# Reordering of the mixer tail against the output projection's operand split: tensor, scalar and vector programs of `outward`

A Trainium2 kernel in raw Bass, reviewed for correctness before it was run.

## The reference

~~~python
import math
import jax
import jax.numpy as jnp
from jax import lax
import numpy as np
D_MODEL = 1024
BATCH = 1
SEQ = 1024
DEPTH = 1
DEC_BATCH = 8
DEC_SEQ = 4
PAST_LEN = 1024
PAGE_SIZE = 128
HEAD_DIM = 64
N_HEADS_A = D_MODEL // HEAD_DIM
D_ATTN = N_HEADS_A * HEAD_DIM
DILATED_BRANCHES = ((128, 1), (512, 4), (2048, 16))
MAX_WINDOW = max(w for w, _ in DILATED_BRANCHES)
BLK = 128
ATTN_SCALE = HEAD_DIM ** -0.5
N_BUCKETS = 32
MAX_EXACT = N_BUCKETS // 2
MAX_DISTANCE = MAX_WINDOW
SSM_HEAD_DIM = 64
N_HEADS_S = D_MODEL // SSM_HEAD_DIM
D_SSM = N_HEADS_S * SSM_HEAD_DIM
SSM_GROUPS = 2
D_STATE = 128
CONV_WIDTH = 4
CONV_DIM = D_SSM + 2 * SSM_GROUPS * D_STATE
SSD_CHUNK = 128
D_MIX = D_ATTN + D_SSM
D_IN_PROJ = 3 * D_ATTN + D_SSM + CONV_DIM + N_HEADS_S
D_FF = 4 * D_MODEL
EPS = 1e-6
kernel_name = 'hymba_dilated_ssd_decoder_step'
def rmsnorm(x, g):
    xf = x.astype(jnp.float32)
    y = xf * lax.rsqrt(jnp.mean(xf * xf, axis=-1, keepdims=True) + EPS)
    return (y * g.astype(jnp.float32)).astype(x.dtype)
def t5_bucket(dist):
    small = dist < MAX_EXACT
    df = jnp.maximum(dist, 1).astype(jnp.float32)
    large = MAX_EXACT + (jnp.log(df / MAX_EXACT) / math.log(MAX_DISTANCE / MAX_EXACT)
                         * (N_BUCKETS - MAX_EXACT)).astype(jnp.int32)
    return jnp.where(small, dist, jnp.minimum(large, N_BUCKETS - 1))
def project(x, norm_mix, w_in, q_norm, k_norm):
    b, t = x.shape[:2]
    p = rmsnorm(x, norm_mix) @ w_in
    q, k, v, z, xbc, dt_raw = jnp.split(
        p, [D_ATTN, 2 * D_ATTN, 3 * D_ATTN, 3 * D_ATTN + D_SSM, 3 * D_ATTN + D_SSM + CONV_DIM], axis=-1)
    q = rmsnorm(q.reshape(b, t, N_HEADS_A, HEAD_DIM), q_norm)
    k = rmsnorm(k.reshape(b, t, N_HEADS_A, HEAD_DIM), k_norm)
    v = v.reshape(b, t, N_HEADS_A, HEAD_DIM)
    return q, k, v, z, xbc, dt_raw
def dilated_branch_prompt(q, k, v, rel_bias, window, dil):
    b, s, h, dh = q.shape
    span = window // dil
    L = s // dil
    nb = -(-L // BLK)
    pad = nb * BLK - L
    def to_phase(t):
        return t.reshape(b, L, dil, h, dh).transpose(0, 2, 1, 3, 4).reshape(b * dil, L, h, dh)
    def key_blocks(t):
        tp = jnp.pad(to_phase(t), ((0, 0), (BLK, pad), (0, 0), (0, 0))).reshape(b * dil, nb + 1, BLK, h, dh)
        return jnp.concatenate([tp[:, :-1], tp[:, 1:]], axis=2)
    qb = jnp.pad(to_phase(q), ((0, 0), (0, pad), (0, 0), (0, 0))).reshape(b * dil, nb, BLK, h, dh)
    kb, vb = key_blocks(k), key_blocks(v)
    rel = jnp.arange(BLK)[:, None] + BLK - jnp.arange(2 * BLK)[None, :]
    band = (rel >= 0) & (rel <= span)
    not_pad = (jnp.arange(nb)[:, None, None] > 0) | (jnp.arange(2 * BLK)[None, None, :] >= BLK)
    valid = band[None] & not_pad
    bias = rel_bias[t5_bucket(jnp.clip(rel, 0, span) * dil)].astype(jnp.float32).transpose(2, 0, 1)
    logits = jnp.einsum('gnqhd,gnkhd->gnhqk', qb, kb, preferred_element_type=jnp.float32) * ATTN_SCALE
    logits = jnp.where(valid[None, :, None], logits + bias[None, None], -jnp.inf)
    m = jnp.max(logits, axis=-1, keepdims=True)
    pr = jnp.exp(logits - m)
    den = jnp.sum(pr, axis=-1)
    o = jnp.einsum('gnhqk,gnkhd->gnqhd', pr, vb.astype(jnp.float32)) / jnp.swapaxes(den, 2, 3)[..., None]
    lse = jnp.swapaxes(m[..., 0] + jnp.log(den), 2, 3)
    def from_phase(t):
        t = t.reshape(b * dil, nb * BLK, *t.shape[3:])[:, :L]
        return t.reshape(b, dil, L, *t.shape[2:]).swapaxes(1, 2).reshape(b, s, *t.shape[2:])
    return from_phase(o), from_phase(lse)
def dilated_branch_sample(q, k_all, v_all, rel_bias, window, dil):
    t = q.shape[1]
    n_past = k_all.shape[1] - t
    span = window // dil
    j = jnp.arange(span + 1)
    idx = n_past + jnp.arange(t)[:, None] - j[None, :] * dil
    valid = idx >= 0
    idx = jnp.maximum(idx, 0)
    kg = k_all[:, idx]
    vg = v_all[:, idx]
    bias = rel_bias[t5_bucket(j * dil)].astype(jnp.float32).T
    logits = jnp.einsum('bthd,btjhd->bthj', q, kg, preferred_element_type=jnp.float32) * ATTN_SCALE
    logits = jnp.where(valid[None, :, None, :], logits + bias[None, None], -jnp.inf)
    m = jnp.max(logits, axis=-1, keepdims=True)
    pr = jnp.exp(logits - m)
    den = jnp.sum(pr, axis=-1)
    o = jnp.einsum('bthj,btjhd->bthd', pr, vg.astype(jnp.float32)) / den[..., None]
    return o, m[..., 0] + jnp.log(den)
def merge_branches(branches):
    outs = jnp.stack([o for o, _ in branches])
    lse = jnp.stack([s for _, s in branches])
    w = jax.nn.softmax(lse, axis=0)
    return jnp.einsum('gbth,gbthd->bthd', w, outs)
def causal_conv(xbc, prior, conv_w, conv_b):
    t = xbc.shape[1]
    xpad = jnp.concatenate([prior, xbc], axis=1)
    out = sum(xpad[:, i:i + t] * conv_w[i] for i in range(CONV_WIDTH)) + conv_b
    return jax.nn.silu(out), xpad[:, t:]
def ssd(xh, dt, a, bm, cm, h0):
    b, s, nh, hp = xh.shape
    q = SSD_CHUNK if s % SSD_CHUNK == 0 else s
    nc = s // q
    g, r = SSM_GROUPS, nh // SSM_GROUPS
    xc = xh.astype(jnp.float32).reshape(b, nc, q, g, r, hp)
    dtc = dt.reshape(b, nc, q, g, r)
    bc = bm.astype(jnp.float32).reshape(b, nc, q, g, D_STATE)
    cc = cm.astype(jnp.float32).reshape(b, nc, q, g, D_STATE)
    cum = jnp.cumsum(dtc * a.reshape(g, r), axis=2)
    causal = jnp.tril(jnp.ones((q, q), bool))[None, None, :, :, None, None]
    seg = cum[:, :, :, None] - cum[:, :, None, :]
    decay = jnp.exp(jnp.where(causal, seg, -jnp.inf))
    cb = jnp.einsum('bcign,bcjgn->bcijg', cc, bc)
    y_diag = jnp.einsum('bcijgr,bcjgrp->bcigrp', cb[..., None] * decay * dtc[:, :, None], xc)
    to_end = jnp.exp(cum[:, :, -1:] - cum) * dtc
    states = jnp.einsum('bcjgn,bcjgr,bcjgrp->bcgrpn', bc, to_end, xc)
    chunk_decay = jnp.exp(cum[:, :, -1])
    def step(hc, inp):
        dec, st = inp
        return dec[..., None, None] * hc + st, hc
    h_last, h_prev = lax.scan(step, h0.astype(jnp.float32).reshape(b, g, r, hp, D_STATE),
                              (jnp.moveaxis(chunk_decay, 1, 0), jnp.moveaxis(states, 1, 0)))
    h_prev = jnp.moveaxis(h_prev, 0, 1)
    y_off = jnp.einsum('bcign,bcigr,bcgrpn->bcigrp', cc, jnp.exp(cum), h_prev)
    return (y_diag + y_off).reshape(b, s, nh, hp), h_last.reshape(b, nh, hp, D_STATE)
def ssm_mixer(z, xbc, dt_raw, conv_prior, h0, conv_w, conv_b, dt_bias, a_log, d_skip, ssm_norm):
    b, t = z.shape[:2]
    xc, conv_state = causal_conv(xbc, conv_prior, conv_w, conv_b)
    xs, bm, cm = jnp.split(xc, [D_SSM, D_SSM + SSM_GROUPS * D_STATE], axis=-1)
    xs = xs.reshape(b, t, N_HEADS_S, SSM_HEAD_DIM)
    bm = bm.reshape(b, t, SSM_GROUPS, D_STATE)
    cm = cm.reshape(b, t, SSM_GROUPS, D_STATE)
    dt = jax.nn.softplus(dt_raw.astype(jnp.float32) + dt_bias.astype(jnp.float32))
    a = -jnp.exp(a_log.astype(jnp.float32))
    y, h_last = ssd(xs, dt, a, bm, cm, h0)
    y = y + xs.astype(jnp.float32) * d_skip.astype(jnp.float32)[:, None]
    y = y.reshape(b, t, D_SSM) * jax.nn.silu(z.astype(jnp.float32))
    yg = y.reshape(b, t, SSM_GROUPS, D_SSM // SSM_GROUPS)
    yg = yg * lax.rsqrt(jnp.mean(yg * yg, axis=-1, keepdims=True) + EPS)
    y = yg.reshape(b, t, D_SSM) * ssm_norm.astype(jnp.float32)
    return y.astype(z.dtype), conv_state, h_last
def residual_out(x, attn_o, ssm_o, w_out, norm_ffn, w_up, w_down):
    h = x + jnp.concatenate([attn_o, ssm_o], axis=-1) @ w_out
    u = rmsnorm(h, norm_ffn) @ w_up
    return h + jnp.square(jax.nn.relu(u)) @ w_down
def setup_inputs(seed: int = 0) -> dict:
    key = jax.random.key(seed)
    ks = jax.random.split(key, 24)
    nrm = jax.random.normal
    win_buf = min(MAX_WINDOW, PAST_LEN)
    def gain(k, n):
        return 1.0 + 0.05 * nrm(k, (DEPTH, n), jnp.float32)
    dt0 = jnp.exp(jax.random.uniform(ks[12], (DEPTH, N_HEADS_S), jnp.float32, math.log(1e-3), math.log(1e-1)))
    return {
        'x_prompt': nrm(ks[0], (BATCH, SEQ, D_MODEL), jnp.float32),
        'x_sample': nrm(ks[1], (DEC_BATCH, DEC_SEQ, D_MODEL), jnp.float32),
        'cache_attn_k': nrm(ks[2], (DEPTH, DEC_BATCH, win_buf, N_HEADS_A, HEAD_DIM), jnp.float32),
        'cache_attn_v': nrm(ks[3], (DEPTH, DEC_BATCH, win_buf, N_HEADS_A, HEAD_DIM), jnp.float32),
        'state_conv': nrm(ks[4], (DEPTH, DEC_BATCH, CONV_WIDTH - 1, CONV_DIM), jnp.float32),
        'state_ssm': 0.1 * nrm(ks[5], (DEPTH, DEC_BATCH, N_HEADS_S, SSM_HEAD_DIM, D_STATE), jnp.float32),
        'norm_mix': gain(ks[6], D_MODEL),
        'w_in': nrm(ks[7], (DEPTH, D_MODEL, D_IN_PROJ), jnp.float32) * D_MODEL ** -0.5,
        'q_norm': gain(ks[8], HEAD_DIM),
        'k_norm': gain(ks[9], HEAD_DIM),
        'rel_bias': 0.5 * nrm(ks[10], (N_BUCKETS, N_HEADS_A), jnp.float32),
        'conv_w': nrm(ks[11], (DEPTH, CONV_WIDTH, CONV_DIM), jnp.float32) * CONV_WIDTH ** -0.5,
        'conv_b': 0.01 * nrm(ks[13], (DEPTH, CONV_DIM), jnp.float32),
        'dt_bias': dt0 + jnp.log(-jnp.expm1(-dt0)),
        'a_log': jnp.log(jax.random.uniform(ks[14], (DEPTH, N_HEADS_S), jnp.float32, 1.0, 16.0)),
        'd_skip': 1.0 + 0.1 * nrm(ks[15], (DEPTH, N_HEADS_S), jnp.float32),
        'ssm_norm': gain(ks[16], D_SSM),
        'w_out': nrm(ks[17], (DEPTH, D_MIX, D_MODEL), jnp.float32) * D_MIX ** -0.5,
        'norm_ffn': gain(ks[18], D_MODEL),
        'w_up': nrm(ks[19], (DEPTH, D_MODEL, D_FF), jnp.float32) * D_MODEL ** -0.5,
        'w_down': nrm(ks[20], (DEPTH, D_FF, D_MODEL), jnp.float32) * D_FF ** -0.5,
    }
def reference(x_prompt, x_sample, cache_attn_k, cache_attn_v, state_conv, state_ssm,
              norm_mix, w_in, q_norm, k_norm, rel_bias, conv_w, conv_b, dt_bias, a_log,
              d_skip, ssm_norm, w_out, norm_ffn, w_up, w_down):
    yp, ys = x_prompt, x_sample
    bp, sp = yp.shape[:2]
    bs, ts = ys.shape[:2]
    keep = min(MAX_WINDOW, sp)
    kp_rows, vp_rows, conv_p, ssm_p = [], [], [], []
    ks_rows, vs_rows, conv_s, ssm_s = [], [], [], []
    for l in range(DEPTH):
        ssm_params = (conv_w[l], conv_b[l], dt_bias[l], a_log[l], d_skip[l], ssm_norm[l])
        ffn_params = (w_out[l], norm_ffn[l], w_up[l], w_down[l])
        q, k, v, z, xbc, dt_raw = project(yp, norm_mix[l], w_in[l], q_norm[l], k_norm[l])
        attn = merge_branches([dilated_branch_prompt(q, k, v, rel_bias, w, d) for w, d in DILATED_BRANCHES])
        attn = attn.reshape(bp, sp, D_ATTN).astype(yp.dtype)
        conv0 = jnp.zeros((bp, CONV_WIDTH - 1, CONV_DIM), yp.dtype)
        h0 = jnp.zeros((bp, N_HEADS_S, SSM_HEAD_DIM, D_STATE), jnp.float32)
        ssm_o, cst, hst = ssm_mixer(z, xbc, dt_raw, conv0, h0, *ssm_params)
        kp_rows.append(k[:, sp - keep:])
        vp_rows.append(v[:, sp - keep:])
        conv_p.append(cst)
        ssm_p.append(hst.astype(yp.dtype))
        yp = residual_out(yp, attn, ssm_o, *ffn_params)
        qs, kn, vn, zs, xbcs, dts = project(ys, norm_mix[l], w_in[l], q_norm[l], k_norm[l])
        k_all = jnp.concatenate([cache_attn_k[l].astype(kn.dtype), kn], axis=1)
        v_all = jnp.concatenate([cache_attn_v[l].astype(vn.dtype), vn], axis=1)
        attn_s = merge_branches([dilated_branch_sample(qs, k_all, v_all, rel_bias, w, d) for w, d in DILATED_BRANCHES])
        attn_s = attn_s.reshape(bs, ts, D_ATTN).astype(ys.dtype)
        ssm_os, csts, hsts = ssm_mixer(zs, xbcs, dts, state_conv[l].astype(ys.dtype), state_ssm[l], *ssm_params)
        ks_rows.append(kn)
        vs_rows.append(vn)
        conv_s.append(csts)
        ssm_s.append(hsts.astype(state_ssm.dtype))
        ys = residual_out(ys, attn_s, ssm_os, *ffn_params)
    new_k_prompt = jnp.stack(kp_rows)
    new_v_prompt = jnp.stack(vp_rows)
    new_conv_prompt = jnp.stack(conv_p)
    new_ssm_prompt = jnp.stack(ssm_p)
    new_k_sample = jnp.stack(ks_rows)
    new_v_sample = jnp.stack(vs_rows)
    new_conv_sample = jnp.stack(conv_s)
    new_ssm_sample = jnp.stack(ssm_s)
    return (yp, ys, new_k_prompt, new_v_prompt, new_conv_prompt, new_ssm_prompt,
            new_k_sample, new_v_sample, new_conv_sample, new_ssm_sample)
_drawn_inputs = setup_inputs
def setup_inputs(seed=0):
    import zlib
    import numpy as np
    out = dict(_drawn_inputs(seed))
    spreads = {}
    factors = {'q_norm': 8.0, 'conv_b': 2.808}
    for name, (base, spread) in spreads.items():
        noise = np.random.default_rng([zlib.crc32(name.encode()), seed]).standard_normal(out[name].shape)
        drawn = base * np.exp(spread * noise) if base else spread * noise
        out[name] = jnp.asarray(drawn.astype(out[name].dtype))
    for name, factor in factors.items():
        out[name] = (out[name] * factor).astype(out[name].dtype)
    return out
~~~

## The kernel before

This version deadlocked:

~~~text
DeadlockException: Deadlock detected!
simulate(): machine quiescent with 27 timeline(s) still parked — deadlock:
  core 0 I-13488: parked on SemWait { wait: SyncWait { sync_type: semaphore, id: 106, ant_name: Some("wo_loaded0"), wait_mode: sem_ge_imm, wait_value: Some(32), wait_reg: None }, receive_overhead_ns: 8 }
  core 0 I-13811: parked on SemWait { wait: SyncWait { sync_type: semaphore, id: 158, ant_name: Some("mix_lo0"), wait_mode: sem_ge_imm, wait_value: Some(7), wait_reg: None }, receive_overhead_ns: 0 }
  core 0 I-14059: parked on DeviceAcquire { device: Engine { engine: PE, component: WAIT_STAGE }, role: OTHER, parts: DeviceParts { mask: 65535, mode: 0 } }
  core 0 I-14059: parked on SemWait { wait: SyncWait { sync_type: semaphore, id: 158, ant_name: Some("mix_lo0"), wait_mode: sem_ge_imm, wait_value: Some(6), wait_reg: None }, receive_overhead_ns: 29 }
  core 0 I-14060: parked on DeviceAcquire { device: Engine { engine: PE, component: WAIT_STAGE }, role: OTHER, parts: DeviceParts { mask: 65535, mode: 0 } }
  core 0 I-14061: parked on DeviceAcquire { device: Engine { engine: PE, component: WAIT_STAGE }, role: OTHER, parts: DeviceParts { mask: 65535, mode: 0 } }
  core 0 I-14062: parked on DeviceAcquire { device: Engine { engine: PE, component: WAIT_STAGE }, role: OTHER, parts: DeviceParts { mask: 65535, mode: 0 } }
  core 0 I-14063: parked on DeviceAcquire { device: Engine { engine: PE, component: WAIT_STAGE }, role: OTHER, parts: DeviceParts { mask: 65535, mode: 0 } }
[cut]
~~~

Parts that the change does not touch are left out, as marked.

~~~python
import math
from contextlib import ExitStack
from dataclasses import dataclass
import numpy as np
import concourse.bass as bass
from concourse import mybir
from concourse.alu_op_type import AluOpType as ALU
ACT = mybir.ActivationFunctionType
F32 = mybir.dt.float32
F32R = mybir.dt.float32r
AX = mybir.AxisListType.X
P = 128
D = 1024
KD = D // P
SEQ = 1024
NT = SEQ // P
NB_DEC, T_DEC = 8, 4
NS = NB_DEC * T_DEC
NTOK = SEQ + NS
NPAD = SEQ + P
PAST = 1024
HD = 64
NH = D // HD
NPAIR = NH // 2
XBC = 1536
NSTATE = 128
WIDTH = 4
DFF = 4 * D
EPS = 1e-6
QK_TILES, XBC_TILES, Z_TILES = 2 * KD, XBC // P, KD
START = 1
NEG = -1e30
BRANCHES = ((128, 1), (512, 4), (2048, 16))
NBUCKET = 32
LMAX = PAST + T_DEC - 1
LLEN = LMAX + P
FAR = P
DENSE = 512
NKEY = FAR + DENSE + T_DEC
VT = (FAR + DENSE) // P
NG = 3
TG = NTOK // NG
GROUPS = tuple((g * TG, TG) for g in range(NG))
FC = 512
FT = FC // P
NFC = DFF // FC
C_IDENT, C_UPPER, C_LOWER, C_ONES, C_HEADONE = 0, P, 2 * P, 3 * P, 4 * P
C_UPPER_S, C_LOWER_S = 5 * P, 5 * P + NS
C_BMASK = C_LOWER_S + NS
C_BROW = C_BMASK + NB_DEC * NS
C_DIAG = C_BROW + NB_DEC
C_SEL = C_DIAG + D
C_END = C_SEL + T_DEC
# ... lines 54 to 88 left out
class Kit:
    def __init__(self, nc, stack, dram):
        self.nc, self.stack = nc, stack
        self.dram = dram
        self.const = stack.enter_context(nc.sbuf_tensor("const", [P, C_END], F32))
# ... lines 94 to 99 left out
    def sems(self, name, n=1):
        stack = self.part.stack if self.part else self.stack
        made = [stack.enter_context(self.nc.semaphore(f"{name}{i}")) for i in range(n)]
# ... lines 103 to 141 left out
class Ring:
    def __init__(self, kit, mem):
        def sb(n, d=F32):
            return mem.enter_context(kit.nc.sbuf_tensor(n, [P, 2, D], d))
# ... lines 146 to 176 left out
VG = 4
VW = D // VG
V_ORDER = (0, 1, 3, 2)
DT_GROUP, V_PARTS = 2, 4
V_WIDTH = (VW, VW, VW + NH, VW)
NTT = NT + 1
def project(kit, small, ring, x_hi, x_lo, x_rinv, neg_a):
    nc, dram = kit.nc, kit.dram
    NQ = QK_TILES
# ... lines 186 to 188 left out
    with ExitStack() as mem:
        def sb(n, s, d=F32):
            return mem.enter_context(nc.sbuf_tensor(n, s, d))
        with ExitStack() as early:
            x = early.enter_context(nc.sbuf_tensor("x", [P, KD, NTOK], F32))
# ... lines 194 to 211 left out
        acc = [mem.enter_context(nc.psum_tensor(f"proj_ps{j}", [P, 3 * 512], F32)) for j in range(2)]
        ssq = [mem.enter_context(nc.psum_tensor(f"proj_ss{j}", [P, 512], F32)) for j in range(2)]
        RT = 400
        X_GROUPS = ((0, 1), (1, 2), (2, 3), (3, 4), (4, 6), (6, 8))
# ... lines 216 to 233 left out
        with nc.Block() as block:
            @block.sync
            def _(sp):
# ... lines 237 to 256 left out
                LOW_AT = {1: NQ - 5, 3: NQ - 4, 6: NQ - 3, 9: NQ - 2, 15: NQ - 1}
# ... lines 258 to 593 left out
TICKS = 12
HALF = NT // 2
RANK = (0, 1, 2, 3, 5, 6, 7, 4)
SCORE_TICK = (4, 4, 5, 5, 9, 10, 12, 7)
SLOTS = (0, 128, 384, 768, 1280, 1920, 2688, 3584, 4608)
PRE = WIDTH - 1 + SEQ + NB_DEC * (WIDTH - 1 + T_DEC)
CONV = PRE - WIDTH + 1
# ... lines 601 to 608 left out
def weave(kit, block, opening, ring, x_hi, x_lo, x_rinv, neg_a):
    nc, dram = kit.nc, kit.dram
    score, piece = tick_table()
    FIRST, LAST = min(score), max(piece) + 2
    NX, NZ, BASE = XBC_TILES, Z_TILES, QK_TILES
    ND = NX + NZ
    UNITS = 3 * KD
    END = LAST + 12
    TURNED = 4
# ... lines 618 to 677 left out
    with ExitStack() as mem:
        def sb(n, s, d=F32):
            return mem.enter_context(nc.sbuf_tensor(n, s, d))
# ... lines 681 to 694 left out
        acc = mem.enter_context(nc.psum_tensor("dense_ps", [P, 3 * 512], F32))
        s_ps = mem.enter_context(nc.psum_tensor("att_s_ps", [P, 1024], F32))
        t_ps = [mem.enter_context(nc.psum_tensor(f"att_t_ps{j}", [P, 512], F32)) for j in range(2)]
        pv_ps = mem.enter_context(nc.psum_tensor("att_pv_ps", [P, 512], F32))
# ... lines 699 to 1106 left out
class Opening:
    def __init__(self, kit, mem):
        def sb(n, s):
            return mem.enter_context(kit.nc.sbuf_tensor(n, s, F32))
# ... lines 1111 to 1113 left out
class Ahead:
    def __init__(self, kit, mem, sems):
        def sb(n, s):
            return mem.enter_context(kit.nc.sbuf_tensor(n, s, F32))
# ... lines 1118 to 1134 left out
KP = 2
NKT = VT + 1
NKEYS = FAR + DENSE + NS
class Mixed:
    pass
def mixers(kit, block, opening, woven, ahead, skip, y_all, y_sums):
    nc, dram = kit.nc, kit.dram
    R = NH * T_DEC
    NC = NT
    KB = NPAIR // KP
    VS = 3
    with ExitStack() as mem:
        def sb(n, s, d=F32):
            return mem.enter_context(nc.sbuf_tensor(n, s, d))
        def ps(n, w):
            return mem.enter_context(nc.psum_tensor(n, [P, w], F32))
# ... lines 1151 to 1163 left out
        with nc.sbuf_tensor("sa_v", [P, VT, D], F32) as v:
# ... lines 1165 to 1171 left out
        OUT = 448
# ... lines 1173 to 1731 left out
def outward(kit, block, mixed, ahead, spent, neg_a, skip, gain, gain_ffn, h, y_sums):
    nc, dram = kit.nc, kit.dram
    sums, sq = y_sums[:, 0, :], y_sums[:, 1, :]
    QS = KD * KD
    PIECES = [7 + KD * (i // 3) + (0, 3, 6)[i % 3] for i in range(2 * NB_DEC)]
    OFF_AT = {q: i // 2 for i, q in enumerate(PIECES) if i % 2 == 0}
    STATE_AT = {q: i // 2 for i, q in enumerate(PIECES) if i % 2 == 1}
    SCALE_AT = {9 + 6 * k: k for k in range(KD)}
    TURN_AT = 54
    UN = FT
    with ExitStack() as mem:
        def sb(n, s, d=F32):
            return mem.enter_context(nc.sbuf_tensor(n, s, d))
        w_raw, stage, oT, xbc, zT, dt = ahead.w_raw, ahead.stage, ahead.oT, ahead.xbc, ahead.zT, ahead.dt
        with ExitStack() as early:
            def sb(n, s, d=F32):
                return early.enter_context(nc.sbuf_tensor(n, s, d))
            state = sb("ss_state", [P, 3, D])
            x_tok, xdt, xw = sb("ss_x", [NS, D]), sb("ss_xdt", [NS, D]), sb("ss_xw", [NS, D])
        def sb(n, s, d=F32):
            return mem.enter_context(nc.sbuf_tensor(n, s, d))
# ... lines 1753 to 1760 left out
        with ExitStack() as early:
            def sb(n, s, d=F32):
                return early.enter_context(nc.sbuf_tensor(n, s, d))
# ... lines 1764 to 1767 left out
        r_lo = mem.enter_context(nc.sbuf_tensor("r_lo", [P, FT, NTOK], F32R))
        relu = stage[:, 0:2, :]
        acc_a = mem.enter_context(nc.psum_tensor("wo_psa", [P, 3 * 512], F32))
        with ExitStack() as early:
            in_ps, off_ps = (early.enter_context(nc.psum_tensor(f"ss_{n}", [P, D], F32)) for n in ("in", "off"))
            misc_ps = early.enter_context(nc.psum_tensor("ss_misc", [P, 512], F32))
        acc_b = mem.enter_context(nc.psum_tensor("wo_psb", [P, 3 * 512], F32))
        ys_ps = mem.enter_context(nc.psum_tensor("ys_ps", [P, 512], F32))
        TOTAL = 384
# ... lines 1777 to 1899 left out
                j = n % 2
                sp.wait_ge(f_split[j], START + UN * i + n // 2)
                src = dram["w_up"] if n < FT else dram["w_down"]
                sp.dma_start(w_raw[:, j, :], src[bass.ds(FT * i + n % FT, 1)].rearrange("o p c -> p (o c)")
                             ).then_inc(f_loaded[j], 16)
            sp.wait_ge(kit.primed, kit.primes)
            sp.wait_ge(w_split, 2 * KD - 1)
            load_f(0, 0)
            sp.wait_ge(w_split, 2 * KD)
            load_f(0, 1)
            further_tiles(sp, load_f)
            for o in range(KD):
                sp.wait_ge(f_added[o % 2], START + KD // 2 * (NFC - 1) + o // 2 + 1)
                sp.dma_start(dram["y"][o * P:(o + 1) * P, :], h[:, o, :]).then_inc(y_stored, 16)
            sp.wait_ge(y_stored, START + 16 * KD)
        @block.tensor
        def _(pe):
            def step(q, groups=range(NG)):
                o, k = q // KD, q % KD
                if k == 0:
                    pe.wait_ge(w_split, o + 1)
                for wt, xt in ((w_hi, m_hi), (w_hi, m_lo), (w_lo, m_hi)):
                    for g in groups:
                        c, w = GROUPS[g]
                        if o and k == 0 and wt is w_hi and xt is m_hi:
                            pe.wait_ge(half_evicted, 3 * (o - 1) + g + 1)
                        mm = pe.matmul(bank(acc_a, c, w), wt[:, o % 2, k, :], xt[:, k, c:c + w],
                                       start=(k == 0 and wt is w_hi and xt is m_hi), stop=(k == KD - 1 and wt is w_lo))
                if o == KD - 1:
                    mm.then_inc(a_used, 1)
                if k == KD - 1 and o < KD - 1 and NG - 1 in groups:
                    mm.then_inc(w_used, 1)
            def carried(b):
                pe.wait_ge(owned, b + 1)
                pe.wait_ge(state_loaded[b % 3], 16 * (b // 3 + 1))
                if b:
                    pe.wait_ge(off_summed, b)
                    pe.wait_ge(total_exp, b)
                pe.matmul(misc_ps[:, TOTAL:TOTAL + NH], row_own[:, b % 2, :], dta[:], start=True,
                          stop=True).then_inc(total_made, 1)
                for g in range(2):
                    mm = pe.matmul(off_ps[0:NS, g * 512:(g + 1) * 512], c_own[:, b % 2, g, :],
                                   state[:, b % 3, g * 512:(g + 1) * 512], start=True, stop=True)
                mm.then_inc(off_made, 1)
            def grown(b):
                if b:
                    pe.wait_ge(updated, b)
                else:
                    pe.wait_ge(in_kept, 1)
                    pe.wait_ge(xw_made, 1)
                for g in range(2):
                    mm = pe.matmul(in_ps[:, g * 512:(g + 1) * 512], b_own[:, b % 2, g * P:(g + 1) * P],
                                   xw[:, g * 512:(g + 1) * 512], start=True, stop=True)
                mm.then_inc(state_made, 1)
            turn_y, sample_gather, norm_sums = mixed.pe_tail
            last = mixed.chunks - 1
            pe.wait_ge(mixed.y_summed, 2 * mixed.chunks)
            pe.wait_ge(mixed.state_summed, 2 * mixed.chunks)
            for k in range(KD):
                pe.wait_ge(a_lo_made, k + 1)
                step(k, (0, 1))
                if k == 0:
                    turn_y(last, 0)
                if k == 1:
                    turn_y(last, 1)
                if k == 2:
                    sample_gather(last)
                if k == 5:
                    norm_sums(last)
            pe.wait_ge(mixed.y_skipped, 2 * mixed.chunks)
            pe.wait_ge(mixed.o_kept, NB_DEC)
            pe.wait_ge(mixed.norm_kept, mixed.chunks)
            pe.wait_ge(loaded, 48)
            for f in range(KD):
                mm = pe.transpose(in_ps[0:NS, f * P:(f + 1) * P], xbc[:, f, :], kit.c(C_IDENT, P))
            mm.then_inc(x_turned, 1)
            for g in range(2):
                pe.transpose(misc_ps[0:NS, g * P:(g + 1) * P], xbc[:, KD + g, :], kit.c(C_IDENT, P))
            for g in range(2):
                mm = pe.matmul(misc_ps[0:NS, 2 * P + g * NS:2 * P + (g + 1) * NS], xbc[:, KD + g, :],
                               xbc[:, KD + 2 + g, :], start=True, stop=True)
            mm.then_inc(bc_made, 1)
            pe.wait_ge(dta_made, 1)
            for s, m in enumerate((C_UPPER_S, C_LOWER_S)):
                mm = pe.matmul(off_ps[0:NS, 512 + s * NH:512 + (s + 1) * NH], kit.c(m, NS, NS), dta[:], start=True, stop=True)
            mm.then_inc(sums_made, 1)
            pe.wait_ge(steps_made, 1)
            pe.matmul(off_ps[0:NS, 0:512], kit.c(C_LOWER_S, NS, NS), steps[:].rearrange("p h t -> p (h t)"),
                      start=True, stop=True).then_inc(seg_made, 1)
            for q in range(QS):
                if q >= KD:
                    step(q)
                else:
                    if q == 0:
                        pe.wait_ge(as_made, 2)
                    step(q, (2,))
                if q == KD - 1:
                    pe.wait_ge(mix_made, 1)
                    pe.wait_ge(xdt_made, 1)
                    pe.wait_ge(kept, 3)
                    for f in range(NH):
                        mm = pe.matmul(in_ps[0:NS, f * HD:(f + 1) * HD], mixm[:, f, :], xdt[:, f * HD:(f + 1) * HD],
                                       start=True, stop=True)
                    mm.then_inc(in_made, 1)
                if q in OFF_AT:
                    carried(OFF_AT[q])
                if q in STATE_AT:
                    grown(STATE_AT[q])
                if q == TURN_AT:
                    pe.wait_ge(finish, 3)
                    pe.wait_ge(total_exp, NB_DEC)
                    for f in range(KD):
                        mm = pe.transpose(misc_ps[:, f * NS:(f + 1) * NS], y[:, f * P:(f + 1) * P], kit.c(C_IDENT, NS, NS))
                    mm.then_inc(y_turned, 1)
            def products(o, groups):
                u = KD + o
                pe.wait_ge(w_split, u + 1)
                for k in range(KD):
                    if o == 0:
                        pe.wait_ge(b_lo_made, k + 1)
                    if o == KD - 1 and k:
                        mm.then_inc(b_used, 1)
                    for wt, xt in ((w_hi, m_hi), (w_hi, m_lo), (w_lo, m_hi)):
                        for g in groups:
                            c, w = GROUPS[g]
                            mm = pe.matmul(bank(acc_of(o), c, w), wt[:, u % 2, k, :], xt[:, k, c:c + w],
                                           start=(k == 0 and wt is w_hi and xt is m_hi),
                                           stop=(k == KD - 1 and wt is w_lo))
                return mm
            pe.wait_ge(finish, 4)
            pe.wait_ge(updated, NB_DEC)
            products(0, (0, 1))
            pe.wait_ge(ys_squared, 1)
            for f in range(KD):
                g = f // (KD // 2)
# ... lines 2035 to 2049 left out
                    pe.wait_ge(f_split[j], START + UN * i + f // 2 + 1)
                    if first and f == 0:
                        pe.wait_ge(added, KD - 1)
                    if first and f == 1:
                        pe.wait_ge(ffn_rooted, 1)
                    if f < 2:
                        pe.wait_ge(f_added[j], START + KD // 2 * i)
                    else:
                        pe.wait_ge(relued[j], START + FT // 2 * i + f // 2)
                    for k in range(KD):
                        if first and f == 0:
                            pe.wait_ge(x_lo_made, k + 1)
                            if k == KD - 3:
                                pe.wait_ge(summed, KD - 1)
                                for c, w in GROUPS:
                                    mm = pe.matmul(bank(acc[1], c, w), kit.c(C_ONES, P), sums[:, c:c + w],
                                                   start=True, stop=True)
                                mm.then_inc(ffn_summed, 1)
                        for wt, xt in ((w_hi, m_hi), (w_hi, m_lo), (w_lo, m_hi)):
                            for c, w in GROUPS:
                                mm = pe.matmul(bank(acc[j], c, w), wt[:, j, k, :], xt[:, k, c:c + w],
                                               start=(k == 0 and wt is w_hi and xt is m_hi),
                                               stop=(k == KD - 1 and wt is w_lo))
                    mm.then_inc(up_made[j], 1)
                for o in range(KD):
                    j, n = o % 2, FT + o // 2
                    s = n % 2
                    if o % 2 == 0:
                        pe.wait_ge(f_split[s], START + UN * i + n // 2 + 1)
                    if o < 2:
                        pe.wait_ge(relued[j], START + FT // 2 * (i + 1))
                    else:
                        pe.wait_ge(f_added[j], START + KD // 2 * i + o // 2)
                    for k in range(FT):
                        if o == 0:
                            pe.wait_ge(r_split[k % 2], START + FT // 2 * i + k // 2 + 1)
                        for wt, xt in ((w_hi, r_hi), (w_hi, r_lo), (w_lo, r_hi)):
                            for c, w in GROUPS:
                                mm = pe.matmul(bank(acc[j], c, w), wt[:, s, (o % 2) * FT + k, :], xt[:, k, c:c + w],
                                               start=(k == 0 and wt is w_hi and xt is r_hi),
                                               stop=(k == FT - 1 and wt is w_lo))
                    mm.then_inc(down_made[j], 1)
            chunk(0, True)
            with pe.Fori(1, NFC) as i:
                chunk(i, False)
        @block.scalar
        def _(act):
            def cast_a(k):
                act.wait_ge(a_loaded[k % 3], 16 * (k // 3 + 1))
                act.activation(m_hi[:, k, 0:SEQ], stage[:, k % 3, 0:SEQ], ACT.Copy).then_inc(a_hi_made, 1)
            square = mixed.act_tail
            act.wait_ge(mixed.k_used, mixed.scores)
            act.wait_ge(mixed.in_made, 2 * mixed.chunks - 2)
            act.wait_ge(mixed.mix_made, 4 * mixed.chunks)
            act.wait_ge(mixed.y_turned, 2 * mixed.chunks - 2)
            cast_a(0)
            cast_a(1)
            cast_a(2)
            square(mixed.chunks - 1)
            act.wait_ge(mixed.y_turned, 2 * mixed.chunks)
            cast_a(3)
            act.wait_ge(mixed.stored, 16)
            cast_a(4)
            act.wait_ge(mixed.o_kept, NB_DEC)
            act.wait_ge(mixed.normed, mixed.chunks)
            act.wait_ge(mixed.v_used, mixed.values)
            act.activation(m_hi[:, :, SEQ:NTOK], oT[:], ACT.Copy).then_inc(as_made, 1)
            cast_a(5)
            act.wait_ge(x_turned, 1)
            act.activation(x_tok[:], in_ps[0:NS, :], ACT.Copy).then_inc(kept, 1)
            act.wait_ge(sums_made, 1)
            act.activation(decays[:].rearrange("p s h -> p (s h)"), off_ps[0:NS, 512:512 + 2 * NH], ACT.Exp).then_inc(kept, 1)
            act.wait_ge(seg_made, 1)
            act.activation(mixm[:].rearrange("p h t -> p (h t)"), off_ps[0:NS, 0:512], ACT.Exp).then_inc(seg_exp, 1)
            act.wait_ge(bc_made, 1)
            act.activation(b_tok[:], misc_ps[0:NS, 0:2 * P], ACT.Copy).then_inc(kept, 1)
            for k in range(6, KD):
                cast_a(k)
            for g in range(2):
                act.activation(y_sums[:, g, 0:SEQ], y_sums[:, g, 0:SEQ], ACT.Sqrt).then_inc(y_rooted, 1)
            for b in range(NB_DEC):
                act.wait_ge(total_made, b + 1)
                if b >= 2:
                    act.wait_ge(decayed, b - 1)
                if b == 0:
                    act.wait_ge(cb_masked, 1)
                act.activation(total[:, b % 2, :], misc_ps[:, TOTAL:TOTAL + NH], ACT.Exp).then_inc(total_exp, 1)
                act.wait_ge(updated, b + 1)
                act.dma_start(dram["ssm_s"][b], state[:, b % 3, :]).then_inc(state_stored[b % 3], 16)
            def cast_b(k):
                act.wait_ge(a_used, k + 1)
                act.wait_ge(y_scaled, k + 1)
                act.activation(m_hi[:, k, 0:SEQ], h[:, k, 0:SEQ], ACT.Copy).then_inc(b_hi_made, 1)
            for k in range(KD):
                cast_b(k)
                if k == 3:
                    act.wait_ge(finish, 5)
                    act.activation(sq_s[:], yT, ACT.Square).then_inc(ys_squared, 1)
            act.wait_ge(ys_floored, 2)
            act.activation(root_s[:], root_s[:], ACT.Sqrt).then_inc(ys_rooted, 1)
            act.wait_ge(ys_scaled, 1)
            act.activation(m_hi[:, :, SEQ:NTOK], yT, ACT.Copy).then_inc(ys_hi, 1)
            for j in range(3):
                act.wait_ge(state_stored[j], 16 * len(range(j, NB_DEC, 3)))
            def square(o):
                act.wait_ge(added, o + 1)
                if o >= 2:
                    act.wait_ge(summed, o - 1)
                act.activation(sq if o else sums, h[:, o, :], ACT.Square).then_inc(squared, 1)
            def cast_x(k):
                act.wait_ge(b_used, k + 1)
                act.activation(m_hi[:, k, :], h[:, k, :], ACT.Copy, scale=gain_ffn[:, k:k + 1]).then_inc(x_hi_made, 1)
            for o in range(KD - 1):
                square(o)
            for k in range(KD - 1):
                cast_x(k)
            square(KD - 1)
            cast_x(KD - 1)
            act.wait_ge(ffn_summed, 1)
            act.wait_ge(eps_set, 1)
            act.wait_ge(summed, KD - 1)
            act.activation(grouped(rinv), in_banks(acc[1]), ACT.Sqrt, bias=eps[:], scale=1.0 / D).then_inc(ffn_rooted, 1)
            act.wait_ge(kit.primed, kit.primes)
            with act.Fori(0, NFC) as i:
                for f in range(FT):
                    j = f % 2
                    u = FT // 2 * i + f // 2
                    act.wait_ge(relued[j], START + u + 1)
                    act.wait_ge(r_split[j], START + u)
                    act.activation(r_sq[:, j, :], relu[:, j, :], ACT.Square).then_inc(r_squared[j], 1)
                    act.wait_ge(r_squared[j], START + u + 1)
                    act.wait_ge(down_made[0], START + KD // 2 * i)
                    act.wait_ge(down_made[1], START + KD // 2 * i)
                    act.activation(r_hi[:, f, :], r_sq[:, j, :], ACT.Copy).then_inc(r_hi_made[j], 1)
                    act.sem_inc(f_used[j], 1)
                for o in range(KD):
                    j = o % 2
                    act.wait_ge(down_made[j], START + KD // 2 * i + o // 2 + 1)
                    if o % 2 == 1:
                        act.sem_inc(f_used[(o // 2) % 2], 1)
        @block.vector
        def _(dve):
            def split_a(k):
                dve.wait_ge(a_hi_made, k + 1)
                dve.tensor_tensor(m_lo[:, k, 0:SEQ], stage[:, k % 3, 0:SEQ], m_hi[:, k, 0:SEQ].bitcast(F32),
                                  ALU.subtract).then_inc(a_lo_made, 1)
            def split_b(k):
                dve.wait_ge(b_hi_made, k + 1)
                dve.tensor_tensor(m_lo[:, k, 0:SEQ], h[:, k, 0:SEQ], m_hi[:, k, 0:SEQ].bitcast(F32),
                                  ALU.subtract).then_inc(b_lo_made, 1)
            def evict(o):
                dve.wait_ge(x_loaded[o % 3], 16 * (o // 3 + 1))
                if o < KD - 1:
                    dve.wait_ge(w_used, o + 1)
                else:
                    dve.wait_ge(a_used, KD)
                for c, w in GROUPS:
                    dve.tensor_tensor(stage[:, o % 3, c:c + w], stage[:, o % 3, c:c + w], bank(acc_a, c, w),
                                      ALU.add).then_inc(half_evicted, 1)
            def own_rows(b):
                if b >= 2:
                    dve.wait_ge(state_made, b - 1)
                if b == 0:
                    dve.wait_ge(kept, 3)
                dve.tensor_tensor(c_own[:, b % 2], xbc[:, KD + 2:KD + 4, :],
                                  kit.c(C_BMASK + b * NS, NS).unsqueeze(1).broadcast_to([P, 2, NS]), ALU.mult)
                own = kit.c(C_BROW + b, 1, NS)
                dve.tensor_tensor(b_own[:, b % 2, :], b_tok[:], own.broadcast_to([NS, 2 * P]), ALU.mult)
                dve.tensor_tensor(row_own[:, b % 2, :], kit.c(C_ONES, P, NS), own.broadcast_to([NS, P]),
                                  ALU.mult).then_inc(owned, 1)
            def take_off(b):
                dve.wait_ge(off_made, b + 1)
                if b == 0:
                    dve.wait_ge(zeroed, 1)
                else:
                    dve.wait_ge(off_summed, b)
                dve.tensor_tensor(off_sum[:], off_sum[:], off_ps[0:NS, :], ALU.add).then_inc(off_summed, 1)
            def decay(b):
                dve.wait_ge(total_exp, b + 1)
                dve.tensor_tensor(heads(state[:, b % 3, :]), heads(state[:, b % 3, :]), per_head(total[:, b % 2, :], P),
                                  ALU.mult).then_inc(decayed, 1)
            def update(b):
                dve.wait_ge(state_made, b + 1)
                dve.wait_ge(decayed, b + 1)
                dve.tensor_tensor(state[:, b % 3, :], state[:, b % 3, :], in_ps[:], ALU.add).then_inc(updated, 1)
            def scale(k):
                dve.wait_ge(y_rooted, k // (KD // 2) + 1)
                dve.scalar_tensor_tensor(out=h[:, k, 0:SEQ], in0=h[:, k, 0:SEQ], scalar=gain[:, k:k + 1],
                                         in1=y_sums[:, k // (KD // 2), 0:SEQ], op0=ALU.mult,
                                         op1=ALU.mult).then_inc(y_scaled, 1)
            keep_own, add_skip, gate, keep_out, keep_norm = mixed.dve_tail
            last = mixed.chunks - 1
            split_a(0)
            keep_own(last)
            add_skip(last, 0)
            split_a(1)
            add_skip(last, 1)
            gate(last)
            split_a(2)
            keep_out(last)
            keep_norm(last - 1)
            split_a(3)
            split_a(4)
            keep_norm(last)
            dve.wait_ge(as_made, 1)
            dve.tensor_tensor(m_lo[:, :, SEQ:NTOK], oT[:], m_hi[:, :, SEQ:NTOK].bitcast(F32), ALU.subtract).then_inc(as_made, 1)
            dve.memset(off_sum[:], 0.0).then_inc(zeroed, 1)
            dve.memset(eps[:], EPS).then_inc(eps_set, 1)
            dve.wait_ge(loaded, 48)
            dve.tensor_tensor(dta[:], dt[:], neg_a[0:NS, :], ALU.mult).then_inc(dta_made, 1)
            dve.wait_ge(dta_made, 1)
            dve.tensor_tensor(steps[:], kit.c(C_UPPER_S, NS, NS).unsqueeze(1).broadcast_to([NS, NH, NS]),
                              per_head(dta[:], NS, NS), ALU.mult).then_inc(steps_made, 1)
            split_a(5)
            dve.wait_ge(kept, 2)
            dve.tensor_tensor(heads(xdt[:]), heads(x_tok[:]), per_head(dt[:], NS), ALU.mult).then_inc(xdt_made, 1)
            dve.wait_ge(kept, 3)
            dve.tensor_tensor(cb[:], misc_ps[0:NS, 2 * P:2 * P + 2 * NS].rearrange("p (g t) -> p g t", g=2),
                              kit.c(C_UPPER_S, NS, NS).unsqueeze(1).broadcast_to([NS, 2, NS]),
                              ALU.mult).then_inc(cb_masked, 1)
            dve.wait_ge(cb_masked, 1)
            dve.wait_ge(seg_exp, 1)
            for g in range(2):
                mv = dve.tensor_tensor(mixm[:, g * NH // 2:(g + 1) * NH // 2, :], mixm[:, g * NH // 2:(g + 1) * NH // 2, :],
                                       cb[:, g, :].unsqueeze(1).broadcast_to([NS, NH // 2, NS]), ALU.mult)
            mv.then_inc(mix_made, 1)
            for k in range(6, KD):
                split_a(k)
            dve.wait_ge(xdt_made, 1)
            dve.tensor_tensor(heads(xw[:]), heads(xdt[:]), per_head(decays[:, 1, :], NS), ALU.mult).then_inc(xw_made, 1)
            dve.wait_ge(in_made, 1)
            dve.tensor_copy(y[:], in_ps[0:NS, :]).then_inc(in_kept, 1)
            dve.tensor_tensor(skipped[:], xbc[:, 0:KD, :], skip[:].unsqueeze(2).broadcast_to([P, KD, NS]),
                              ALU.mult)
            own_rows(0)
            for q in range(KD - 1, QS):
                if q % KD == KD - 1 and q < QS - 1:
                    evict(q // KD)
                if q in SCALE_AT:
                    scale(SCALE_AT[q])
                if q in OFF_AT:
                    b = OFF_AT[q]
                    take_off(b)
                    if b + 1 < NB_DEC:
                        own_rows(b + 1)
                    decay(b)
                if q in STATE_AT:
                    update(STATE_AT[q])
                if q == max(STATE_AT):
                    dve.wait_ge(off_summed, NB_DEC)
                    dve.tensor_tensor(heads(off_sum[:]), heads(off_sum[:]), per_head(decays[:, 0, :], NS),
                                      ALU.mult).then_inc(finish, 1)
                    dve.wait_ge(finish, 1)
                    dve.wait_ge(in_kept, 1)
                    dve.tensor_tensor(y[:], y[:], off_sum[:], ALU.add).then_inc(finish, 2)
                if q == TURN_AT:
                    dve.wait_ge(y_turned, 1)
                    dve.tensor_tensor(yT, misc_ps[:, 0:KD * NS].rearrange("p (f t) -> p f t", f=KD), skipped[:],
                                      ALU.add).then_inc(finish, 1)
                    dve.wait_ge(finish, 4)
                    dve.tensor_tensor(yT, yT, zT[:], ALU.mult).then_inc(finish, 1)
            for k in range(KD):
                split_b(k)
            evict(KD - 1)
            dve.wait_ge(ys_summed, 1)
            dve.tensor_scalar(root_s[:].rearrange("p g t -> p (g t)"), ys_ps[:, 0:2 * NS], 2.0 / D, EPS, ALU.mult,
                              ALU.add).then_inc(ys_floored, 1)
            dve.wait_ge(ys_floored, 1)
            dve.reciprocal(root_s[:], root_s[:]).then_inc(ys_floored, 1)
            dve.wait_ge(ys_rooted, 1)
            for k in range(KD):
                mv = dve.scalar_tensor_tensor(out=h[:, k, SEQ:NTOK], in0=h[:, k, SEQ:NTOK], scalar=gain[:, k:k + 1],
                                              in1=root_s[:, k // (KD // 2), :], op0=ALU.mult, op1=ALU.mult)
            mv.then_inc(ys_scaled, 1)
            dve.wait_ge(ys_hi, 1)
            dve.tensor_tensor(m_lo[:, :, SEQ:NTOK], yT, m_hi[:, :, SEQ:NTOK].bitcast(F32),
                              ALU.subtract).then_inc(ys_lo, 1)
            def add_square(o):
                dve.wait_ge(squared, o + 1)
                if o >= 2:
                    dve.wait_ge(summed, o - 1)
                dve.tensor_tensor(sums, sums, sq, ALU.add).then_inc(summed, 1)
            def add_part(o):
                dve.wait_ge(part_loaded[o], 16)
                if o < KD - 1:
                    dve.wait_ge(w_used, KD + o)
                else:
                    dve.wait_ge(b_used, KD)
                dve.tensor_tensor(grouped(h[:, o, :]), grouped(h[:, o, :]), in_banks(acc_of(o)),
                                  ALU.add).then_inc(added, 1)
            def split_x(k):
                dve.wait_ge(x_hi_made, k + 1)
                dve.scalar_tensor_tensor(out=m_lo[:, k, :], in0=h[:, k, :], scalar=gain_ffn[:, k:k + 1],
                                         in1=m_hi[:, k, :].bitcast(F32), op0=ALU.mult,
                                         op1=ALU.subtract).then_inc(x_lo_made, 1)
# ... lines 2345 to 2377 left out
PAR_MIX, PAR_Q, PAR_K, PAR_FFN, PAR_SSM, PAR_SKIP = (KD * n for n in range(6))
PAR_END = 6 * KD
def build(nc, dram):
    with ExitStack() as stack:
        kit = Kit(nc, stack, dram)
        small = stack.enter_context(nc.sbuf_tensor("params", [P, PAR_END], F32))
        neg_a = stack.enter_context(nc.sbuf_tensor("neg_a", [P, NH], F32))
# ... lines 2385 to 2388 left out
        with ExitStack() as mem:
            x_hi = mem.enter_context(nc.sbuf_tensor("u_hi", [P, KD, NTOK], F32R))
            x_lo = mem.enter_context(nc.sbuf_tensor("u_lo", [P, KD, NTOK], F32R))
            x_rinv = mem.enter_context(nc.sbuf_tensor("x_rinv", [P, NTOK], F32))
# ... lines 2393 to 2399 left out
        h = stack.enter_context(nc.sbuf_tensor("h", [P, KD, NTOK], F32))
        y_sums = stack.enter_context(nc.sbuf_tensor("y_sums", [P, 2, NTOK], F32))
# ... lines 2402 to 2414 left out
def lay_out(a):
# ... lines 2416 to 2427 left out
    params = np.concatenate([by_tile(f["norm_mix"][0]),
                             by_tile(np.tile(f["q_norm"][0], NH)), by_tile(np.tile(f["k_norm"][0], NH)),
# ... lines 2430 to 2449 left out
_OUTS = {"y": (D, NTOK), "qk": (2 * D, NTOK), "v": (NTOK, D), "conv_tail": (P, XBC_TILES * 27),
         "ssm_p": (NSTATE, D), "ssm_s": (NB_DEC, NSTATE, D)}
_SCRATCH = {"xbc": (XBC, NTOK), "z": (D, NTOK), "dt": (NPAD, NH), "mix": (D, SEQ), "table": (NH, LLEN), "bias_rows": (NH * P, SEQ),
            "bias_sample": (NH * T_DEC, NKEY), "qk_low": (2 * D, SEQ), "cum_rows": (NT * NH, P), "part": (D, NTOK)}
def kernel(**inputs):
# ... lines 2455 to 2458 left out
    for name, a in lay_out(inputs).items():
        arrays[f"in_{name}"] = a
        dram[name] = nc.dram_tensor(f"in_{name}", a.shape, F32, kind="ExternalInput").ap()
    for name, shape in _OUTS.items():
        dram[name] = nc.dram_tensor(f"out_{name}", shape, F32, kind="ExternalOutput").ap()
    for name, shape in _SCRATCH.items():
        dram[name] = nc.dram_tensor(f"tmp_{name}", shape, F32).ap()
# ... lines 2466 to 2484 left out
~~~

## The change

The first contraction pass of the output projection runs on column groups 0 and 1 while the last mixer chunk finishes on the tensor, scalar and vector engines. The change issues the last chunk's norm sums one contraction step earlier. It also makes the high and low halves of attention tiles 5 to 7 together, ahead of the sample SSM preparation that needs PE's work after the pass. All eight tiles are then ready before the PE work that follows the pass, and the SSM preparation that needs that PE work comes after.

~~~diff
--- before.py
+++ after.py
@@ -1963,9 +1963,9 @@
                 if k == 1:
                     turn_y(last, 1)
                 if k == 2:
                     sample_gather(last)
-                if k == 5:
+                if k == 4:
                     norm_sums(last)
             pe.wait_ge(mixed.y_skipped, 2 * mixed.chunks)
             pe.wait_ge(mixed.o_kept, NB_DEC)
             pe.wait_ge(mixed.norm_kept, mixed.chunks)
@@ -2113,19 +2113,18 @@
             act.wait_ge(mixed.o_kept, NB_DEC)
             act.wait_ge(mixed.normed, mixed.chunks)
             act.wait_ge(mixed.v_used, mixed.values)
             act.activation(m_hi[:, :, SEQ:NTOK], oT[:], ACT.Copy).then_inc(as_made, 1)
-            cast_a(5)
+            for k in range(5, KD):
+                cast_a(k)
             act.wait_ge(x_turned, 1)
             act.activation(x_tok[:], in_ps[0:NS, :], ACT.Copy).then_inc(kept, 1)
             act.wait_ge(sums_made, 1)
             act.activation(decays[:].rearrange("p s h -> p (s h)"), off_ps[0:NS, 512:512 + 2 * NH], ACT.Exp).then_inc(kept, 1)
             act.wait_ge(seg_made, 1)
             act.activation(mixm[:].rearrange("p h t -> p (h t)"), off_ps[0:NS, 0:512], ACT.Exp).then_inc(seg_exp, 1)
             act.wait_ge(bc_made, 1)
             act.activation(b_tok[:], misc_ps[0:NS, 0:2 * P], ACT.Copy).then_inc(kept, 1)
-            for k in range(6, KD):
-                cast_a(k)
             for g in range(2):
                 act.activation(y_sums[:, g, 0:SEQ], y_sums[:, g, 0:SEQ], ACT.Sqrt).then_inc(y_rooted, 1)
             for b in range(NB_DEC):
                 act.wait_ge(total_made, b + 1)
@@ -2259,9 +2258,10 @@
             dve.tensor_tensor(dta[:], dt[:], neg_a[0:NS, :], ALU.mult).then_inc(dta_made, 1)
             dve.wait_ge(dta_made, 1)
             dve.tensor_tensor(steps[:], kit.c(C_UPPER_S, NS, NS).unsqueeze(1).broadcast_to([NS, NH, NS]),
                               per_head(dta[:], NS, NS), ALU.mult).then_inc(steps_made, 1)
-            split_a(5)
+            for k in range(5, KD):
+                split_a(k)
             dve.wait_ge(kept, 2)
             dve.tensor_tensor(heads(xdt[:]), heads(x_tok[:]), per_head(dt[:], NS), ALU.mult).then_inc(xdt_made, 1)
             dve.wait_ge(kept, 3)
             dve.tensor_tensor(cb[:], misc_ps[0:NS, 2 * P:2 * P + 2 * NS].rearrange("p (g t) -> p g t", g=2),
@@ -2272,10 +2272,8 @@
             for g in range(2):
                 mv = dve.tensor_tensor(mixm[:, g * NH // 2:(g + 1) * NH // 2, :], mixm[:, g * NH // 2:(g + 1) * NH // 2, :],
                                        cb[:, g, :].unsqueeze(1).broadcast_to([NS, NH // 2, NS]), ALU.mult)
             mv.then_inc(mix_made, 1)
-            for k in range(6, KD):
-                split_a(k)
             dve.wait_ge(xdt_made, 1)
             dve.tensor_tensor(heads(xw[:]), heads(xdt[:]), per_head(decays[:, 1, :], NS), ALU.mult).then_inc(xw_made, 1)
             dve.wait_ge(in_made, 1)
             dve.tensor_copy(y[:], in_ps[0:NS, :]).then_inc(in_kept, 1)
~~~

## The check

The check is the build for the chip, then a run in the instruction-level simulator with its race detector on. The run must end, and the outputs must be finite and agree with the reference within bounds. The ways it can end:

A. it passes
B. a data race: two accesses to the same memory (SBUF, PSUM or DRAM) that nothing orders, a PSUM bank conflict among them
C. a semaphore race: a wait that different increments can meet, or an increment or clear that is not ordered with a wait and can change what the wait sees
D. deadlock or hang: instructions wait on each other for ever, whether the build finds the cycle, the simulator stops, or the run times out
E. NaN or inf turns up in an output or on the way
F. wrong values: finite, but they differ from the reference by more than the check allows
G. a read of memory that was never written or still holds another tile's data, or an access out of bounds
H. the build refuses the kernel: no space, an operand or instruction that the hardware rules do not allow, or a check of the builder such as low-precision accumulation
I. the chip stops the program with an error

## The review, before the run

**The old cycle.** PE was parked on `mix_lo0 >= 6`, which is `pe.wait_ge(a_lo_made, k + 1)` at k = 5. The sixth increment comes from `split_a(5)`. On DVE that split stood behind `keep_norm(last)`, and on ACT `cast_a(5)` stood behind `act.wait_ge(mixed.normed, mixed.chunks)`. Both need `norm_sums(last)`, which PE issued only after step 5.

A second cycle lay behind it. Casts and splits 6 and 7 followed `bc_made` and `mix_made`, which PE can signal only after all eight steps.

**New order, traced.**
- The report shows that five splits had completed. So `cast_a(4)`, `mixed.stored`, `square(last)`, `gate(last)` and `keep_out(last)` are all reachable.
- `norm_sums(last)` now follows step 4, which needs `a_lo_made >= 5`. Its input from `square(last)` is issued before `cast_a(3)`, and `keep_norm(last - 1)` comes before `split_a(3)`.
- `keep_norm(last)` and ACT's `normed` wait can then clear. ACT writes the sample columns, increments `as_made`, and casts 5, 6 and 7 without waiting on later PE work.
- DVE passes `as_made`, computes `dta` and `steps`, then splits 5 to 7. `a_lo_made` reaches 8 and PE leaves its loop.
- PE's `x_turned`, `bc_made`, `sums_made` and `seg_made` need `loaded`, `dta_made` and `steps_made`. None of these depends on a later PE step.
- ACT supplies `kept` 1 to 3 and `seg_exp`. DVE then supplies `xdt_made` and `mix_made`, and PE's q = 7 work proceeds.

**Other parked waits.** The `mix_lo0 >= 7` wait fits the residual load into stage slot 0, which held tile 6. The `wo_loaded0 >= 32` wait fits the next weight load queued behind it. The first is released once `a_lo_made` reaches 7, the second once it reaches 8.

**Stage slots.** Tiles 5, 6 and 7 use slots 2, 0 and 1, freed by splits 2, 3 and 4. All of those precede the new positions. `evict(0)` reads slot 0 after `x_loaded[0]`. A load that waits for seven splits follows both readers of tile 6, because `split_a` waits on `a_hi_made`.

**Counts.** `a_hi_made` and `a_lo_made` still total 8. `kept` totals 3, `as_made` 2 (ACT, then DVE after its wait), and `norm_kept` is unchanged. Each moved increment keeps its single producer, so no new semaphore race appears.

**PSUM.** The early steps write only two 352-column groups, each in its own `acc_a` bank, after `y_summed` and `state_summed`. Group 2 and the `in_ps`, `off_ps` and `misc_ps` banks still wait for `y_skipped`, `o_kept` and `norm_kept`. ACT reads `off_ps` from column 512 while the `seg` matmul writes columns 0 to 511, which is another bank. Each bank's first matmul still carries the start flag.

**Least trusted place.** `cast_a(6)` and `cast_a(7)` now write `m_hi` without PE's `norm_kept` wait behind them, and the mixers' SBUF layout is not shown.
- ACT already holds `o_kept`, `normed`, `v_used` and `stored`. In DVE order, `keep_out(last)` follows `add_skip` and `gate`, so `o_kept` covers their reads.
- The preceding `m_hi[:, :, SEQ:NTOK]` copy already writes columns 1024 to 1055 of tiles 6 and 7 under the same waits.
- What is not covered is `keep_norm(last)`. It appears to move PSUM sums into `y_sums`, which is a separate live allocation.
- DVE's writes to `m_lo` tiles 5 to 7 follow `as_made` and `keep_norm(last)`.

`y_sums` square roots remain safe: ACT reaches them after `x_turned`, which PE signals after waiting for `a_lo_made` to reach 8, and splits 5 to 7 follow `keep_norm(last)` in DVE's order.

**Numerics and later phases.** The arithmetic is identical, with the same subtraction and the same three hi/lo products. The later loops keep their relative order: `carried`, `grown`, `evict`, `scale` and the TURN work. `finish` reaches 3 at q = 47, before q = 54. The remaining risk is hidden aliasing in the overlapped tail, since the deadlocked run never got past it.

Chances: A 0.71, B 0.13, C 0.02, D 0.07, E 0.01, F 0.03, G 0.01, H 0.01, I 0.01.

Forecast: A

## The result

The version passed the check. It also gave the right result on a Trainium2 chip.

## Why

**The cycle before.** PE was parked on `mix_lo0 >= 6`. That value fits `pe.wait_ge(a_lo_made, k + 1)` at k = 5, though the line that names the semaphore is left out.
- In PE's code order, the step for k = 5 stood before `norm_sums(last)`.
- In DVE's order, `keep_norm(last)` stood before `split_a(5)`.
- In ACT's order, `act.wait_ge(mixed.normed, mixed.chunks)` stood before `cast_a(5)`.

Read with their names, those two need the norm sums, so PE waited for a split held behind its own later work. The bodies of `norm_sums` and `keep_norm` are left out. The deadlock there and the pass here agree with this reading.

**The first half of the fix.** `if k == 4:` puts `norm_sums(last)` after a step that needs only `a_lo_made >= 5`. `split_a(0)` to `split_a(4)` all stand before `keep_norm(last)` on DVE, and PE's old wait for 6 shows that PE had already got past 5.

**The second half.** The old ACT program had `act.wait_ge(x_turned, 1)` before casts 6 and 7. PE increments `x_turned` only after its loop, whose last trip needs `a_lo_made >= 8`. On DVE, splits 6 and 7 stood behind `dve.wait_ge(kept, 2)`, and `kept` comes from ACT after `x_turned`. So the printed lines hold a second cycle. Now `for k in range(5, KD)` stands before these waits on both engines. Inside those loops, ACT waits only on loads and DVE only on ACT's casts.

Either half alone would have failed by these lines. With only `norm_sums` moved, PE stops at `a_lo_made >= 7`. With only one engine's loop moved, the other still holds tiles 6 and 7. No run of these variants is shown.

**The stage slots.** Tiles 5, 6 and 7 use slots 2, 0 and 1 through `stage[:, k % 3, 0:SEQ]`. Each cast waits on `16 * (k // 3 + 1)`, which is 32, 48 and 48. Each split waits on `a_hi_made >= k + 1`, so a loader that waits on the split count follows both readers. The loader lines are left out; the parked wait for 7 fits such a guard for tile 6. A guard one too low could have let the next load race with a split.

**The columns read early.** `TG` is 352, so groups 0 and 1 end at column 704, below `SEQ`. Group 2 holds columns 704 to 1055, the sample columns included, and runs only after `pe.wait_ge(as_made, 2)`. ACT increments once, and DVE increments again after waiting for 1. The wait for 2 names DVE's write of the `m_lo` sample columns directly. PE's earlier wait for `a_lo_made >= 8` also follows that write, because splits 5 to 7 come after it in DVE's order.

**The square roots.** With the casts moved up, the in-place `ACT.Sqrt` on `y_sums` directly follows the copy into `b_tok`. Its order still holds: ACT passed `x_turned`, and PE sent that after its wait for `a_lo_made >= 8`, and splits 5 to 7 follow `keep_norm(last)` in DVE's order.

**Counts and numerics.** Casts and splits still number eight each. `kept` reaches 3 in the same order, and the arithmetic is unchanged.

**Not settled.** The SBUF layout under `m_hi` and `m_lo` is left out, so only the runs speak to the question of aliasing with mixer buffers. The engine of the `mix_lo0 >= 7` wait and any gain in time are not shown.

## On a chip

The Trainium skill's PSUM page says that written-bits persist from whatever kernel last ran on the core. In the code shown, each projection group opens with `start=(k == 0 and wt is w_hi and xt is m_hi)`, which does not depend on that state. The reported chip run gave the right result, but nothing shown says how many runs or starting states it covered.

## The review in hindsight

The forecast was right. The deciding step was to follow `a_lo_made` through all three engines in code order, find the second cycle behind the first, and show that the change broke both: "ACT writes the sample columns, increments `as_made`, and casts 5, 6 and 7 without waiting on later PE work."

There is a real flaw in detail. The review says that the old casts and splits 6 and 7 "followed `bc_made` and `mix_made`, which PE can signal only after all eight steps." `mix_made` is incremented by DVE, in `mv.then_inc(mix_made, 1)`. The first PE signal in ACT's way was `x_turned`, and DVE was held through `kept` and `seg_exp`. The conclusion stands, because all of these lead back to PE's work after the loop.

The doubt about hidden aliasing was fairly kept as a chance and not as a finding, since the buffer layout is left out.

## What to carry to other kernels

When a deadlock report names one parked wait, write down each engine's program order around it and look for the next wait that would park after the first is freed. Here the printed lines held a second cycle behind the reported one. When work is moved on one engine, check whether its partner on another engine must move too, then recount the semaphores and check that the early consumer reads only columns already made.
